# A change to a kernel

A Trainium2 kernel in Tile for eight cores. Each change is traced through the code before it is run; then its result is given, and at the end why.

## The inputs

From the reference program:

~~~python
D_MODEL = 2048
BATCH = 1
SEQ = 512
DEPTH = 1
CTX_LEN = 256
GRID_W = 64
ROPE_BASE = 10000.0
EPS = 1e-6
NEG = -1e30
BLOCK = 128
MLA_HEADS = 8
MLA_NOPE = 128
MLA_ROPE = 64
MLA_V = 128
MLA_Q_RANK = 512
MLA_KV_RANK = 512
MLA_WIDTH = MLA_HEADS * MLA_V
SWA_HEADS = 16
SWA_KV_HEADS = 4
SWA_GROUP = SWA_HEADS // SWA_KV_HEADS
SWA_HEAD_DIM = 64
SWA_WIDTH = SWA_HEADS * SWA_HEAD_DIM
SWA_KV_WIDTH = SWA_KV_HEADS * SWA_HEAD_DIM
WINDOW = 128
IN_SPLITS = (MLA_Q_RANK, MLA_KV_RANK, MLA_ROPE, MLA_WIDTH,
             SWA_WIDTH, SWA_KV_WIDTH, SWA_KV_WIDTH, SWA_WIDTH,
             D_MODEL, D_MODEL)
IN_WIDTH = 512 + 512 + 64 + 1024 + 1024 + 256 + 256 + 1024 + 2 * D_MODEL
kernel_name = "hybrid_mla_swa_sink_gated_dit_block"
_drawn_inputs = setup_float32
def setup_float32(seed: int = 0) -> dict:
    key = jax.random.key(0)
    ks = jax.random.split(key, 20)
    D = D_MODEL
    def nrm(k, shape, fan_in):
        return jax.random.normal(k, shape, jnp.float32) * (fan_in ** -0.5)
    return {
        "x": jax.random.normal(ks[0], (BATCH, SEQ, D), jnp.float32),
        "c": jax.random.normal(ks[1], (BATCH, D), jnp.float32),
        "ctx": jax.random.normal(ks[2], (BATCH, CTX_LEN, D), jnp.float32),
        "c_ctx": jax.random.normal(ks[3], (D,), jnp.float32),
        "w_ada": nrm(ks[4], (DEPTH, D, 3 * D), D),
        "b_ada": 0.02 * jax.random.normal(ks[5], (DEPTH, 3 * D), jnp.float32),
        "norm_g": 1.0 + 0.02 * jax.random.normal(ks[6], (DEPTH, D), jnp.float32),
        "w_in": nrm(ks[7], (DEPTH, D, IN_WIDTH), D),
        "b_in": 0.02 * jax.random.normal(ks[8], (DEPTH, IN_WIDTH), jnp.float32),
        "q_norm_g": 1.0 + 0.02 * jax.random.normal(ks[9], (DEPTH, MLA_Q_RANK), jnp.float32),
        "kv_norm_g": 1.0 + 0.02 * jax.random.normal(ks[10], (DEPTH, MLA_KV_RANK), jnp.float32),
        "w_uq": nrm(ks[11], (DEPTH, MLA_Q_RANK, MLA_HEADS * (MLA_NOPE + MLA_ROPE)), MLA_Q_RANK),
        "w_ukv": nrm(ks[12], (DEPTH, MLA_KV_RANK, MLA_HEADS * (MLA_NOPE + MLA_V)), MLA_KV_RANK),
        "sink": jax.random.normal(ks[13], (DEPTH, SWA_HEADS), jnp.float32),
        "w_branch_a": nrm(ks[14], (DEPTH, MLA_WIDTH, D), MLA_WIDTH),
        "w_branch_b": nrm(ks[15], (DEPTH, SWA_WIDTH, D), SWA_WIDTH),
        "w_out": nrm(ks[16], (DEPTH, D, D), D),
        "final_g": 1.0 + 0.02 * jax.random.normal(ks[17], (D,), jnp.float32),
    }
def setup_float32(seed=0):
    import zlib
    import numpy as np
    out = dict(_drawn_inputs(seed))
    spreads = {}
    factors = {'b_ada': 5.177,
     'norm_g': 8.0,
     'b_in': 7.587,
     'q_norm_g': 8.0,
     'kv_norm_g': 8.0,
     'sink': 8.0,
     'final_g': 2.826}
    for name, (base, spread) in spreads.items():
        noise = np.random.default_rng([zlib.crc32(name.encode()), seed]).standard_normal(out[name].shape)
        drawn = base * np.exp(spread * noise) if base else spread * noise
        out[name] = __import__('jax').numpy.asarray(drawn.astype(out[name].dtype))
    for name, factor in factors.items():
        out[name] = (out[name] * factor).astype(out[name].dtype)
    return out
def setup_inputs():
    return {k: jnp.asarray(v).astype(jnp.bfloat16) for k, v in setup_float32(0).items()}
~~~

## The kernel

This version passes the check below.

~~~python
import numpy as np
import ml_dtypes
from concourse import mybir, bass
ALL = ("core_a", "core_b", "hbm")
G = [list(range(8))]
bf = mybir.dt.bfloat16
hf = mybir.dt.float16
f32 = mybir.dt.float32
AF = mybir.ActivationFunctionType
OP = mybir.AluOpType
AX = mybir.AxisListType
EPS = 1e-6
NP, KV = 2048, 512
def input_shard_spec():
    return {
        "x": (None, None, ALL),
        "ctx": (None, None, ALL),
        "norm_g": (None, ALL),
        "w_uq": (None, None, ALL),
        "w_ukv": (None, None, ALL),
        "sink": (None, ALL),
        "w_branch_a": (None, None, ALL),
        "w_branch_b": (None, None, ALL),
        "w_out": (None, None, ALL),
        "final_g": (ALL,),
    }
def _tables():
    n = np.arange(16, dtype=np.float32)
    inv = (10000.0 ** (-n / 16)).astype(np.float32)
    s = np.arange(512)
    pos = [(s // 64).astype(np.float32), (s % 64).astype(np.float32)]
    cos = np.zeros((128, 512), np.float32)
    sin = np.zeros((128, 512), np.float32)
    perm = np.zeros((128, 128), np.float32)
    for d in range(128):
        e = d % 64
        ang = pos[e // 32] * inv[e % 16]
        cos[d], sin[d] = np.cos(ang), np.sin(ang)
        if e % 32 < 16:
            perm[d + 16, d] = -1.0
        else:
            perm[d - 16, d] = 1.0
    q = np.arange(128)[:, None]
    k = np.arange(128)[None, :]
    mprev = np.where(k >= q, 0.0, -1e30)
    mnext = np.where(k <= q, 0.0, -1e30)
    cb = np.concatenate([np.eye(128), perm, mprev, mnext], axis=1).astype(ml_dtypes.bfloat16)
    rows = [t[:64].T.reshape(4, 128, 64).transpose(1, 0, 2) for t in (cos, sin)]
    sgn = np.where(np.arange(64) % 32 < 16, -1.0, 1.0).astype(np.float32)
    mix = np.concatenate([cos[:64], sin[:64]], axis=0)
    first = np.concatenate([mix, rows[0].reshape(128, 256), (rows[1] * sgn).reshape(128, 256)], axis=1)
    return first.astype(np.float16), np.concatenate([cos, sin], axis=1).astype(np.float16), cb
def kernel(tc, ins, outs):
    nc = tc.nc
    out = outs[0]
    rt_np, cs_np, cb_np = _tables()
    rt_d = nc.inline_tensor(rt_np, name="rt_tab")
    cs_d = nc.inline_tensor(cs_np, name="cs_tab")
    cb_d = nc.inline_tensor(cb_np, name="cb_tab")
    pid = nc.sync.partition_id()
    pidv = nc.vector.partition_id()
    w_in, b_in, w_ada, b_ada = ins["w_in"], ins["b_in"], ins["w_ada"], ins["b_ada"]
    V, S, T, P = nc.vector, nc.scalar, nc.tensor, nc.gpsimd
    with (
        tc.sbuf_pool(name="sb", bufs=1) as sb,
        tc.sbuf_pool(name="wk", bufs=2) as wk,
        tc.psum_pool(name="pa", bufs=3) as pa,
        tc.psum_pool(name="ps", bufs=2) as psS,
        tc.psum_pool(name="pt", bufs=1) as pt,
        tc.manual_schedule(),
    ):
        xs = sb.tile([128, 6, 256], bf, name="xs")
        CT = sb.tile([32, 128], bf, name="CT")
        VA = sb.tile([8, 128], bf, name="VA")
        VT = sb.tile([16, 128], bf, name="VT")
        cb = sb.tile([128, 512], bf, name="cb")
        wad = [sb.tile([128, 16, 256], bf, tag="wad%d" % i, name="wad%d" % i) for i in range(3)]
        bB = sb.tile([128, 72], bf, name="bB")
        def ld_ada(s, k0, k1):
            nc.sync.dma_start(
                out=wad[s][:, k0:k1, :],
                in_=w_ada[0, k0 * 128:k1 * 128, bass.ds(pid * 256 + s * 2048, 256)].rearrange("(k p) c -> p k c", p=128))
        def ld_win(t, off, n):
            nc.sync.dma_start(out=t, in_=w_in[0, :, bass.ds(pid * n + off, n)].rearrange("(k p) c -> p k c", p=128))
        def vcol(row, src, n):
            nc.sync.dma_start(out=VT[row - 8:row - 8 + n, :], in_=src)
        ones = sb.tile([128, 128], bf, name="ones")
        mhalf = sb.tile([128, 12], f32, name="mhalf")
        V.memset(mhalf[:], -0.5)
        V.memset(ones[:], 1.0)
        warm = sb.tile([1, 4], f32, name="warm")
        nc.sync.dma_start(out=xs[:, 0:4, :], in_=ins["x"][0].rearrange("(t p) c -> p t c", p=128))
        nc.sync.dma_start(out=cb[:], in_=cb_d[:])
        nc.scalar.dma_start(out=xs[:, 4:6, :], in_=ins["ctx"][0].rearrange("(t p) c -> p t c", p=128))
        nc.scalar.dma_start(out=CT[0:16, :], in_=ins["c"][0].rearrange("(k p) -> k p", p=128))
        nc.scalar.dma_start(out=CT[16:32, :], in_=ins["c_ctx"][:].rearrange("(k p) -> k p", p=128))
        S.activation(warm[:], mhalf[0:1, 0:4], AF.Tanh)
        ld_ada(1, 0, 8)
        ld_ada(0, 0, 8)
        nc.sync.dma_start(out=VA[0:2, :], in_=ins["norm_g"][0].rearrange("(k p) -> k p", p=128))
        nc.sync.dma_start(
            out=VA[2:8, :], in_=b_ada[0].rearrange("(s c) -> s c", s=3)[:, bass.ds(pid * 256, 256)].rearrange("s (k p) -> s k p", p=128))
        identb, perm, mprev, mnext = (cb[:, i * 128:(i + 1) * 128] for i in range(4))
        idh = sb.tile([128, 128], hf, name="idh")
        ident = idh[:]
        wA = sb.tile([128, 16, 128], bf, name="wA")
        wB = sb.tile([128, 16, 72], bf, name="wB")
        wQ = sb.tile([128, 16, 128], bf, name="wQ", tag="wq0")
        wGA = sb.tile([128, 16, 128], bf, name="wGA", tag="wq1")
        wGB = sb.tile([128, 16, 128], bf, name="wGB", tag="wgb")
        wMA = sb.tile([128, 16, 256], bf, name="wMA")
        wMB = sb.tile([128, 16, 256], bf, name="wMB")
        cst = sb.tile([128, 1024], hf, name="cst")
        rtab = sb.tile([128, 1024], hf, name="rtab")
        mixT = rtab[:, 0:512]
        cosR, sinR = (rtab[:, a:a + 256].rearrange("p (t c) -> p t c", t=4) for a in (512, 768))
        cosT, sinT = cst[:, 0:512], cst[:, 512:1024]
        wuq = sb.tile([128, 4, 256], bf, name="wuq")
        wukv = sb.tile([128, 4, 256], bf, name="wukv")
        fgb = sb.tile([128, 256], bf, name="fgb")
        skb = sb.tile([128, 2], bf, name="skb")
        ssx = sb.tile([128, 6], f32, name="ssx")
        SX = sb.tile([128, 8, 6], f32, name="SX")
        hT = sb.tile([128, 6, 2, 128], hf, name="hT")
        H = sb.tile([128, 6, 8, 2, 128], hf, name="H")
        cg = sb.tile([128, 768], hf, name="cg")
        CGM = sb.tile([128, 8192], hf, name="CGM")
        CG1 = CGM[:, 0:4096].rearrange("p (r c) -> p r c", r=8)
        CG2 = CGM[:, 4096:6144].rearrange("p (r c) -> p r c", r=8)
        cs = sb.tile([128, 6], f32, name="cs")
        CS = sb.tile([128, 2, 8, 4], f32, name="CS")
        bkp = sb.tile([128, 6, 8], hf, name="bkp")
        BKP = sb.tile([128, 8, 6, 8], hf, name="BKP")
        bkv = sb.tile([128, 6, 64], hf, name="bkv")
        BKV = sb.tile([128, 8, 6, 64], hf, name="BKV")
        hb = sb.tile([128, 512], bf, name="hb")
        HB = sb.tile([128, 2, 8, 256], bf, name="HB")
        ha = sb.tile([128, 512], bf, name="ha")
        HA = sb.tile([128, 8, 512], bf, name="HA")
        mg = sb.tile([128, 4, 2, 128], bf, name="mg")
        MG = CGM[:].bitcast(bf).rearrange("p (h r i c) -> p h r i c", h=4, r=8, i=2)
        YGf = [t[:].rearrange(pat).bitcast(f32)[:, 0:8 * 131].rearrange("p (r c) -> p r c", r=8)
               for t, pat in ((wMA, "p k c -> p (k c)"), (wMB, "p k c -> p (k c)"), (wad[2], "p k c -> p (k c)"))]
        YGf += [t.rearrange("p r c -> p (r c)").bitcast(f32)[:, 0:8 * n].rearrange("p (r c) -> p r c", r=8) for t, n in ((HB[:, 0], 64), (HA[:], 67))]
        YG = [t.bitcast(bf) for t in YGf]
        YS = [t[:, :, 128:131] for t in YGf[0:3]] + [YGf[4][:, :, 64:67]]
        ygs = sb.tile([128, 2, 131], f32, name="ygs")
        shared = [wMA, wMB, wad[2], SX, H, CGM, CS, BKP, BKV, HB, HA]
        with tc.collective(replica_groups=G, shared_outs=[t[:] for t in shared], sems=24) as cc:
            sem_i = iter(cc.sems)
            def bcast(pairs, pats):
                sem = next(sem_i)
                inc = 0
                for (dst, src), pat in zip(pairs, pats):
                    inc += cc.remote_dma_broadcast_einops(dst, src, remote_sem=sem, repeat=pat, exact_deps=False)
                cc.wait_inc(sem, inc, acquire=[d for d, _ in pairs])
            def after_here(*tiles):
                for t in tiles:
                    P.memset(t, 0.0)
            for t in range(6):
                j = wk.tile([128, 256], bf, tag="junk%d" % (t in (3, 5)), bufs=1)
                if t in (3, 5):
                    S.activation(j[:], xs[:, t, :], AF.Square, accum_out=ssx[:, t:t + 1])
                else:
                    V.scalar_tensor_tensor(j[:], xs[:, t, :], 1.0, xs[:, t, :], OP.mult, OP.mult, accum_out=ssx[:, t:t + 1])
            bcast([(SX[:], ssx[:])], ["R p c -> S p R c"])
            after_here(wad[1][0:1, 8, 0:1])
            for k0, k1 in ((8, 14), (14, 16)):
                ld_ada(1, k0, k1)
                ld_ada(0, k0, k1)
            ld_win(wA[:], 0, 128)
            vcol(16, ins["q_norm_g"][0].rearrange("(k p) -> k p", p=128), 4)
            vcol(20, ins["kv_norm_g"][0].rearrange("(k p) -> k p", p=128), 4)
            vcol(8, b_in[0, bass.ds(pid * 128, 128)].rearrange("(k p) -> k p", p=128), 1)
            vcol(9, b_in[0, 1088:3136].rearrange("(s c) -> s c", s=2)[:, bass.ds(pid * 128, 128)], 2)
            vcol(11, b_in[0, bass.ds(pid * 128 + 3648, 128)].rearrange("(k p) -> k p", p=128), 1)
            vcol(12, b_in[0, 4672:8768].rearrange("(s c) -> s c", s=2)[:, bass.ds(pid * 256, 256)].rearrange("s (k p) -> s k p", p=128), 4)
            th = sb.tile([32, 128], f32, name="th")
            sc = sb.tile([32, 128], f32, name="sc")
            scb = sb.tile([32, 128], hf, name="scb")
            S.activation(th[:], CT[:], AF.Tanh, scale=0.5)
            V.tensor_copy(idh[:], identb)
            V.scalar_tensor_tensor(sc[:], th[:], 1.0, CT[:], OP.add, OP.mult)
            V.tensor_scalar(scb[:], sc[:], 0.5, None, OP.mult)
            tp = pt.tile([128, 1024], hf, tag="tr")
            tpb = tp[:, 64:128].bitcast(bf)
            T.transpose(tp[:, 0:32], scb[:], ident[0:32, 0:32])
            sT = sb.tile([128, 2, 16], hf, name="sT")
            V.tensor_copy(sT[:], tp[:, 0:32].rearrange("p (a k) -> p a k", a=2))
            def acc_tile(name):
                return pa.tile([128, 512], f32, tag="acc", bufs=2, name=name)
            def out_tile(name, dt=f32):
                return pa.tile([128, 2048 // (4 if dt == f32 else 2)], dt, tag="aO", bufs=1, name=name)
            xT = [psS.tile([128, 1024], f32, tag="S", name="xT%d" % i) for i in range(2)]
            ad = [pa.tile([128, 512], f32, tag="acc" if i < 2 else "aO", bufs=2 if i < 2 else 1, name="ad%d" % i) for i in range(3)]
            ad.append(pt.tile([128, 512], f32, tag="tr", name="ad3"))
            va = sb.tile([128, 8], f32, name="va")
            vt0 = sb.tile([128, 2], f32, name="vt0")
            tva = xT[0][:, 768:896].bitcast(bf)
            def ada(k0, k1):
                for k in range(k0, k1):
                    for s in range(2):
                        for i in range(2):
                            T.matmul(ad[2 * s + i][:, 0:2], lhsT=wad[s][:, k, i * 128:(i + 1) * 128], rhs=sT[:, :, k], start=(k == 0), stop=(k == 15))
            ada(0, 8)
            def warm_up(n):
                for _ in range(n):
                    T.matmul(xT[1][:, 768:1024], lhsT=identb, rhs=cb[:, 0:256], start=True, stop=True)
            warm_up(2)
            sxs = sb.tile([128, 6], f32, name="sxs")
            V.tensor_reduce(sxs[:], SX[:].rearrange("p r c -> p c r"), AX.X, OP.add)
            V.tensor_scalar(sxs[:], sxs[:], 1.0 / NP, EPS, OP.mult, OP.add)
            rsx = sb.tile([128, 6], f32, name="rsx")
            P.tensor_tensor(rsx[:], sxs[:], mhalf[:, 0:6], OP.pow)
            dg = sb.tile([128, 6, 128], hf, name="dg", tag="xn")
            for t in range(6):
                V.tensor_scalar(dg[:, t, :], ident, rsx[:, t:t + 1], None, OP.mult)
                for i in range(2):
                    T.matmul(xT[i][:, t * 128:(t + 1) * 128], lhsT=xs[:, t, i * 128:(i + 1) * 128], rhs=dg[:, t, :], start=True, stop=True)
            T.transpose(tva[:, 0:8], VA[:], identb[0:8, 0:8])
            V.tensor_copy(va[:], tva[:, 0:8])
            V.tensor_scalar(vt0[:], va[:, 4:6], 1.0, None, OP.add)
            ada(8, 16)
            Gs = sb.tile([128, 2, 2], f32, name="Gs")
            Sh = sb.tile([128, 2, 2], f32, name="Sh")
            for i in range(2):
                V.tensor_scalar(Gs[:, i, :], ad[2 + i][:, 0:2], vt0[:, i:i + 1], va[:, i:i + 1], OP.add, OP.mult)
                S.activation(Sh[:, i, :], ad[i][:, 0:2], AF.Identity, bias=va[:, 2 + i:3 + i])
            def ld_wMA(k0, k1):
                nc.sync.dma_start(
                    out=wMA[:, k0:k1, :],
                    in_=w_in[0, k0 * 128:k1 * 128, bass.ds(pid * 256 + 4672, 256)].rearrange("(k p) c -> p k c", p=128))
            for t0, t1 in ((0, 1), (1, 2), (2, 3), (3, 4), (4, 6)):
                a = 0 if t0 < 4 else 1
                if t0 == 4:
                    after_here(wMA[0:1, 4, 0:1])
                    ld_wMA(4, 8)
                    ld_wMA(8, 16)
                for i in range(2):
                    src = xT[i][:, t0 * 128:t1 * 128].rearrange("p (t c) -> p t c", c=128)
                    if i == 0:
                        V.tensor_scalar(hT[:, t0:t1, i, :], src, Gs[:, i, a:a + 1], Sh[:, i, a:a + 1], OP.mult, OP.add)
                    else:
                        S.activation(hT[:, t0:t1, i, :], src, AF.Identity, scale=Gs[:, i, a:a + 1], bias=Sh[:, i, a:a + 1])
                bcast([(H[:, t], hT[:, t]) for t in range(t0, t1)], ["R p i c -> S p R i c"] * (t1 - t0))
                if t0 == 0:
                    V.memset(wMA[0:1, 0, 0:1], 0.0)
                    ld_wMA(0, 4)
            after_here(wB[0:1, 0, 0:1])
            ld_win(wB[:, :, 0:64], 3136, 64)
            ld_win(wB[:, :, 64:72], 1024, 8)
            nc.sync.dma_start(out=bB[:, 0:64], in_=b_in[0:1, bass.ds(pid * 64 + 3136, 64)].to_broadcast([128, 64]))
            nc.sync.dma_start(out=bB[:, 64:72], in_=b_in[0:1, bass.ds(pid * 8 + 1024, 8)].to_broadcast([128, 8]))
            wps = acc_tile("wps")
            for _ in range(7):
                T.matmul(wps[:], lhsT=identb, rhs=cb[:], start=True, stop=True)
            tv = pt.tile([128, 1024], bf, tag="tr", name="tv")
            vt = sb.tile([128, 24], f32, name="vt")
            gown = sb.tile([128, 1], f32, name="gown")
            hm = sb.tile([128, 8], f32, name="hm")
            T.transpose(tv[:, 0:16], VT[:], identb[0:16, 0:16])
            V.tensor_copy(vt[:, 8:24], tv[:, 0:16])
            V.tensor_copy(gown[:], vt[:, bass.ds(pidv + 16, 1)])
            V.tensor_scalar(hm[:], vt[:, 8:16], 0.5, None, OP.mult)
            sq = sb.tile([128, 768], bf, name="sq")
            def lat_mm(t0, t1, ps):
                for k in range(16):
                    T.matmul(ps, lhsT=wA[:, k, :], rhs=H[:, t0:t1, k // 2, k % 2, :], start=(k == 0), stop=(k == 15))
                sl = slice(t0 * 128, t1 * 128)
                V.tensor_scalar(cg[:, sl], ps, vt[:, 8:9], gown[:], OP.add, OP.mult)
                S.activation(sq[:, sl], ps, AF.Square, bias=vt[:, 8:9])
            def lat_send(c0, c1):
                pss = pt.tile([128, 512], f32, tag="tr", name="pss")
                for t in range(c0, c1):
                    T.matmul(pss[:, t:t + 1], lhsT=sq[:, t * 128:(t + 1) * 128], rhs=ones[:, 0:1], start=True, stop=True)
                V.tensor_copy(cs[:, c0:c1], pss[:, c0:c1])
                gdst, h = (CG1, 0) if c0 == 0 else (CG2, 1)
                bcast([(gdst, cg[:, c0 * 128:c1 * 128]), (CS[:, h, :, 0:c1 - c0], cs[:, c0:c1])], ["R p c -> S p R c"] * 2)
            tm = sb.tile([128, 4, 512], bf, name="tm")
            def mgate(j, k0, k1, halves=(0, 1)):
                for k in range(k0, k1):
                    for h in halves:
                        T.matmul(pm[j][:, h * 512:h * 512 + 256], lhsT=wMA[:, k, j * 128:(j + 1) * 128], rhs=H[:, 2 * h:2 * h + 2, k // 2, k % 2, :],
                                 start=(k == 0), stop=(k == 15))
            def mgate_done(j):
                S.activation(tm[:, j, :].rearrange("p (h c) -> p h c", h=2), pm[j][:].rearrange("p (h c) -> p h c", h=2)[:, :, 0:256],
                             AF.Tanh, bias=hm[:, 4 + j:5 + j], scale=0.5)
            def kv_mm(t0, t1):
                for t in range(t0, t1):
                    o = psb[:, t * 72:(t + 1) * 72]
                    for k in range(16):
                        T.matmul(o, lhsT=H[:, t, k // 2, k % 2, :], rhs=wB[:, k, :], start=(k == 0), stop=(k == 15))
            pm = [psS.tile([128, 1024], f32, tag="S", name="pm%d" % j) for j in range(2)]
            def lat(t0, t1):
                pl = acc_tile("pl%d" % t0)
                lat_mm(t0, t1, pl[:, 0:(t1 - t0) * 128])
            lat(0, 1)
            lat(1, 2)
            mgate(0, 0, 4, (0,))
            lat(2, 3)
            mgate(1, 0, 4, (0,))
            lat(3, 4)
            mgate(0, 0, 4, (1,))
            lat_send(0, 4)
            after_here(wuq[0:1, 0, 0:1], wukv[0:1, 0, 0:1], rtab[0:1, 0:1])
            nc.sync.dma_start(out=wuq[:, :, 0:192], in_=ins["w_uq"][0].rearrange("(k p) c -> p k c", p=128))
            nc.sync.dma_start(out=wukv[:], in_=ins["w_ukv"][0].rearrange("(k p) c -> p k c", p=128))
            nc.sync.dma_start(out=rtab[:], in_=rt_d[:])
            mgate(1, 0, 4, (1,))
            mgate(0, 4, 8)
            mgate(1, 4, 8)
            mgate(0, 8, 12)
            psb = out_tile("psb")
            lat(4, 6)
            kv_mm(0, 6)
            bb = bB[:].unsqueeze(1).to_broadcast([128, 6, 72])
            pb6 = psb[:, 0:432].rearrange("p (t c) -> p t c", t=6)
            V.tensor_tensor(bkp[:], pb6[:, :, 64:72], bb[:, :, 64:72], OP.add)
            lat_send(4, 6)
            bcast([(BKP[:], bkp[:])], ["R p t c -> S p R t c"])
            V.tensor_tensor(bkv[:], pb6[:, :, 0:64], bb[:, :, 0:64], OP.add)
            bcast([(BKV[:], bkv[:])], ["R p t c -> S p R t c"])
            mgate(0, 12, 16)
            mgate_done(0)
            mgate(1, 8, 16)
            mgate_done(1)
            wbr = sb.tile([128, 16, 256], bf, tag="wad0", name="wbr")
            wbb, wba = wbr[:, 0:8, :], wbr[:, 8:16, :]
            wo = sb.tile([128, 16, 256], bf, tag="wad1", name="wo")
            after_here(wQ[0:1, 0, 0:1])
            ld_win(wQ[:], 2112, 128)
            ld_win(wGA[:], 1088, 128)
            nc.sync.dma_start(out=cst[:], in_=cs_d[:])
            nc.sync.dma_start(out=skb[:], in_=ins["sink"][0:1, :].to_broadcast([128, 2]))
            ld_win(wGB[:], 3648, 128)
            ld_ada(2, 0, 16)
            nc.sync.dma_start(out=wo[:], in_=ins["w_out"][0].rearrange("(k p) c -> p k c", p=128))
            ld_win(wMB[:], 6720, 256)
            nc.sync.dma_start(out=wba, in_=ins["w_branch_a"][0].rearrange("(k p) c -> p k c", p=128))
            nc.sync.dma_start(out=wbb, in_=ins["w_branch_b"][0].rearrange("(k p) c -> p k c", p=128))
            nc.sync.dma_start(out=fgb[:], in_=ins["final_g"][:].unsqueeze(0).to_broadcast([128, 256]))
            ga = sb.tile([128, 512], bf, name="ga")
            gb = sb.tile([128, 512], bf, name="gb")
            qraw = sb.tile([128, 512], hf, name="qraw")
            gbc = sb.tile([128, 256], hf, name="gbc")
            def ev_gate(g, col):
                def ev(ps):
                    t = wk.tile([128, 512], hf, tag="gt", name="gt")
                    z = wk.tile([128, 512], bf, tag="gz", name="gz")
                    S.activation(t[:], ps[:], AF.Tanh, bias=hm[:, col - 8:col - 7], scale=0.5)
                    S.activation(z[:], ps[:], AF.Identity, bias=hm[:, col - 8:col - 7], scale=0.5)
                    w = wk.tile([128, 512], f32, tag="gw", bufs=1, name="gw")
                    P.tensor_tensor(w[:], t[:], z[:], OP.mult)
                    P.tensor_tensor(g[:], w[:], z[:], OP.add)
                return ev
            def ev_q(ps):
                S.activation(qraw[:], ps[:], AF.Identity, bias=vt[:, 10:11])
            def ev_m(j):
                def ev(ps):
                    S.activation(tm[:, j, :], ps[:], AF.Tanh, bias=hm[:, 4 + j:5 + j], scale=0.5)
                return ev
            gT = sb.tile([128, 2], f32, name="gT")
            dgg = sb.tile([128, 2, 128], hf, name="dgg")
            def filler():
                for name, w, c0, ev in (("q", wQ, 0, ev_q), ("ga", wGA, 0, ev_gate(ga, 9)), ("gb", wGB, 0, ev_gate(gb, 11)),
                                        ("mb0", wMB, 0, ev_m(2)), ("mb1", wMB, 128, ev_m(3))):
                    ps = acc_tile("f" + name)
                    for k in range(16):
                        T.matmul(ps[:], lhsT=w[:, k, c0:c0 + 128], rhs=H[:, 0:4, k // 2, k % 2, :], start=(k == 0), stop=(k == 15))
                        if k < 15:
                            yield None
                    ev(ps)
                    yield name
            def out_gate():
                ps = pt.tile([128, 512], f32, tag="tr", name="pg")
                for i in range(2):
                    for k in range(16):
                        T.matmul(ps[:, i:i + 1], lhsT=wad[2][:, k, i * 128:(i + 1) * 128], rhs=sT[:, 0, k:k + 1], start=(k == 0), stop=(k == 15))
                for i in range(2):
                    V.tensor_scalar(gT[:, i:i + 1], ps[:, i:i + 1], va[:, 6 + i:7 + i], 0.5, OP.add, OP.mult)
                    V.tensor_scalar(dgg[:, i, :], ident, gT[:, i:i + 1], None, OP.mult)
            def gate_wo(ps):
                T.matmul(ps, lhsT=ones[:], rhs=dgg[:].rearrange("p i c -> p (i c)"), start=True, stop=True)
                yield
                V.tensor_copy(gbc[:], ps)
                for k in range(0, 16, 4):
                    P.tensor_tensor(wo[:, k:k + 4, :], wo[:, k:k + 4, :], gbc[:].unsqueeze(1).to_broadcast([128, 4, 256]), OP.mult)
                yield
            fgen = filler()
            done = set()
            def fill(n):
                for _ in range(n):
                    r = next(fgen, "end")
                    if r:
                        done.add(r)
            def fill_until(name):
                while name not in done and "end" not in done:
                    fill(1)
            def rope(dsts, raw):
                ps = acc_tile("rps")
                T.matmul(ps[:], lhsT=perm, rhs=raw, start=True, stop=True)
                t1 = wk.tile([128, 512], hf, tag="rope1", name="t1")
                t2 = wk.tile([128, 512], hf, tag="rope2", name="t2")
                V.tensor_tensor(t1[:], raw, cosT, OP.mult)
                V.tensor_tensor(t2[:], ps[:], sinT, OP.mult)
                for dst, a, b in dsts:
                    V.tensor_tensor(dst, t1[a:b, :], t2[a:b, :], OP.add)
            swap = [lambda ap, h=h: ap.rearrange("p t (b h c) -> p t b h c", b=2, h=2)[:, :, :, h, :] for h in range(2)]
            def rope_rows(dst, raw):
                t1 = wk.tile([128, 4, 64], hf, tag="rr1", bufs=1, name="rr1")
                t2 = wk.tile([128, 4, 64], hf, tag="rr2", bufs=1, name="rr2")
                V.tensor_tensor(t1[:], raw[:, 0:4, :], cosR, OP.mult)
                for h in range(2):
                    V.tensor_tensor(swap[h](t2[:]), swap[1 - h](raw[:, 0:4, :]), swap[h](sinR), OP.mult)
                for c in (0, 64):
                    V.tensor_tensor(dst[:, 0:4, c:c + 64], t1[:], t2[:], OP.add)
                    V.tensor_copy(dst[:, 4:6, c:c + 64], raw[:, 4:6, :])
            wr, wx = (wuq[:, :, c:c + 64].rearrange("p k (b h c) -> p k b h c", b=2, h=2) for c in (128, 192))
            V.tensor_scalar(wx[:, :, :, 0, :], wr[:, :, :, 1, :], -1.0, None, OP.mult)
            V.tensor_copy(wx[:, :, :, 1, :], wr[:, :, :, 0, :])
            css = sb.tile([128, 2, 6], f32, name="css")
            rc = sb.tile([128, 2, 6], f32, name="rc")
            for h, (c0, c1) in enumerate(((0, 4), (4, 6))):
                V.tensor_reduce(css[:, :, c0:c1], CS[:, h, :, 0:c1 - c0].rearrange("p (a r) c -> p a c r", a=2), AX.X, OP.add)
                V.tensor_scalar(css[:, :, c0:c1], css[:, :, c0:c1], 1.0 / KV, EPS, OP.mult, OP.add)
                P.tensor_tensor(rc[:, :, c0:c1], css[:, :, c0:c1], mhalf[:, 0:2 * (c1 - c0)].rearrange("p (a c) -> p a c", a=2), OP.pow)
            qsc = sb.tile([128, 4], f32, name="qsc")
            nqsc = sb.tile([128, 4], f32, name="nqsc")
            qn = sb.tile([128, 512], hf, name="qn")
            qr = sb.tile([128, 512], hf, name="qr")
            kv = sb.tile([128, 6, 256], hf, name="kv", tag="xn")
            kT = sb.tile([128, 768], hf, name="kT")
            kp = sb.tile([128, 6, 128], hf, name="kp")
            kraw = sb.tile([128, 6, 64], hf, name="kraw")
            kpT = sb.tile([128, 768], hf, name="kpT")
            def mla_kv(t0, t1):
                for t in range(t0, t1):
                    ps = acc_tile("kvp") if t % 2 else psS.tile([128, 512], f32, tag="S", name="kvp")
                    o = ps[:, 0:256]
                    src = CG1[:, :, t * 128:(t + 1) * 128] if t < 4 else CG2[:, :, (t - 4) * 128:(t - 3) * 128]
                    for k in range(4):
                        T.matmul(o, lhsT=src[:, 4 + k, :], rhs=wukv[:, k, :], start=(k == 0), stop=(k == 3))
                    if t % 2:
                        V.tensor_scalar(kv[:, t, :], o, rc[:, 1, t:t + 1], None, OP.mult)
                    else:
                        S.activation(kv[:, t, :], o, AF.Copy, scale=rc[:, 1, t:t + 1])
            V.tensor_copy(kraw[:].rearrange("p t (r c) -> p t r c", r=8), BKP[:].rearrange("p r t c -> p t r c"))
            rope_rows(kp, kraw)
            psq = acc_tile("psq")
            for k in range(4):
                T.matmul(psq[:], lhsT=wuq[:, k, 128:256], rhs=CG1[:, k, :], start=(k == 0), stop=(k == 3))
            V.tensor_tensor(qr[:], psq[:], mixT, OP.mult)
            psn = acc_tile("psn")
            for k in range(4):
                T.matmul(psn[:], lhsT=wuq[:, k, 0:128], rhs=CG1[:, k, :], start=(k == 0), stop=(k == 3))
            S.copy(qn[:], psn[:])
            tp = pt.tile([128, 1024], hf, tag="tr")
            for t in range(6):
                T.transpose(tp[:, t * 128:(t + 1) * 128], kp[:, t, :], ident)
            S.copy(kpT[:], tp[:, 0:768])
            mla_kv(0, 2)
            V.tensor_scalar(qsc[:], rc[:, 0, 0:4], 192.0 ** -0.5, None, OP.mult)
            V.tensor_scalar(nqsc[:], qsc[:], -1.0, None, OP.mult)
            mla_kv(2, 4)
            mla_kv(4, 6)
            tp = pt.tile([128, 1024], hf, tag="tr")
            fill(4)
            for t in range(6):
                T.transpose(tp[:, t * 128:(t + 1) * 128], kv[:, t, 0:128], ident)
            V.tensor_copy(kT[:, 0:384], tp[:, 0:384])
            S.copy(kT[:, 384:768], tp[:, 384:768])
            fill(4)
            def flip(p, n, eng, side=None):
                tp = pt.tile([128, 1024], hf, tag="tr", name="tp")
                for j in range(n // 128):
                    T.transpose(tp[:, j * 128:(j + 1) * 128], p[:, j * 128:(j + 1) * 128], ident)
                if side:
                    more = side(tp[:, 512:1024])
                    next(more)
                pT = wk.tile([128, 768], hf, tag="pT", bufs=3, name="pT")
                if eng is S:
                    S.copy(pT[:, 0:n], tp[:, 0:n])
                else:
                    V.tensor_copy(pT[:, 0:n], tp[:, 0:n])
                if side:
                    next(more)
                return pT
            Oa = sb.tile([128, 512], hf, name="Oa")
            Ob = sb.tile([128, 512], hf, name="Ob")
            acc = {}
            def mla_scores(b):
                Sp = psS.tile([128, 1024], f32, tag="S", name="Sp")
                bs = slice(b * 128, (b + 1) * 128)
                for c0, c1 in ((0, 512), (512, 768)):
                    T.matmul(Sp[:, c0:c1], lhsT=qn[:, bs], rhs=kT[:, c0:c1], start=True, stop=False)
                    T.matmul(Sp[:, c0:c1], lhsT=qr[:, bs], rhs=kpT[:, c0:c1], start=False, stop=True)
                st = wk.tile([128, 4], f32, tag="st", bufs=6, name="st")
                V.tensor_reduce(st[:, 0:1], Sp[:, 0:768], AX.X, OP.max)
                V.tensor_scalar(st[:, 1:2], st[:, 0:1], nqsc[:, b:b + 1], None, OP.mult)
                p = wk.tile([128, 768], hf, tag="p", bufs=3, name="p")
                S.activation(p[:], Sp[:, 0:768], AF.Exp, bias=st[:, 1:2], scale=qsc[:, b:b + 1], accum_out=st[:, 2:3])
                return p, 768, st
            def mla_values(b, pT, st):
                if b == 0:
                    acc["a"] = out_tile("mlo")
                po = acc["a"]
                bs = slice(b * 128, (b + 1) * 128)
                for t in range(6):
                    T.matmul(po[:, bs], lhsT=pT[:, t * 128:(t + 1) * 128], rhs=kv[:, t, 128:256], start=(t == 0), stop=(t == 5))
                V.reciprocal(st[:, 3:4], st[:, 2:3])
                V.tensor_scalar(Oa[:, bs], po[:, bs], st[:, 3:4], None, OP.mult)
            def win_tiles(b):
                return [t for t in (b - 1, b, b + 1) if 0 <= t < 4]
            def swa_scores(b, h):
                tiles = win_tiles(b)
                nw = len(tiles) * 128
                n = nw + 256
                Sp = psS.tile([128, 1024], f32, tag="S", name="Sw")
                q_ = qs[:, h, b * 128:(b + 1) * 128]
                T.matmul(Sp[:, 0:nw], lhsT=q_, rhs=ksT[:, tiles[0] * 128:tiles[0] * 128 + nw], start=True, stop=False)
                for mt, m in ((b - 1, mprev), (b + 1, mnext)):
                    if mt in tiles:
                        o = (mt - tiles[0]) * 128
                        last = mt == b + 1 or b == 3
                        T.matmul(Sp[:, o:o + 128], lhsT=identb, rhs=m, start=False, stop=last)
                if nw == 256:
                    T.matmul(Sp[:, 256:512], lhsT=q_, rhs=ksT[:, 512:768], start=True, stop=True)
                else:
                    T.matmul(Sp[:, 384:512], lhsT=q_, rhs=ksT[:, 512:640], start=True, stop=True)
                    T.matmul(Sp[:, 512:640], lhsT=q_, rhs=ksT[:, 640:768], start=True, stop=True)
                T.matmul(Sp[:, n:n + 1], lhsT=ones[:], rhs=skc[:, h:h + 1], start=True, stop=True)
                st = wk.tile([128, 4], f32, tag="st", bufs=6, name="st")
                V.tensor_reduce(st[:, 0:1], Sp[:, 0:n + 1], AX.X, OP.max)
                V.tensor_scalar(st[:, 1:2], st[:, 0:1], -0.125, None, OP.mult)
                p = wk.tile([128, 768], hf, tag="p", bufs=3, name="pw")
                S.activation(p[:, 0:n + 1], Sp[:, 0:n + 1], AF.Exp, bias=st[:, 1:2], scale=0.125, accum_out=st[:, 2:3])
                return p, n, st
            def swa_values(b, h, pT, st):
                if (b, h) == (0, 0):
                    acc["b"] = out_tile("swo")
                sl = slice(b * 128 + h * 64, b * 128 + (h + 1) * 64)
                o = acc["b"][:, sl]
                vt_ = win_tiles(b) + [4, 5]
                for j, t in enumerate(vt_):
                    T.matmul(o, lhsT=pT[:, j * 128:(j + 1) * 128], rhs=vS[:, t, :], start=(j == 0), stop=(j == len(vt_) - 1))
                V.reciprocal(st[:, 3:4], st[:, 2:3])
                S.activation(Ob[:, sl], o, AF.Copy, scale=st[:, 3:4])
            def heads_out(O, g, dst, tp, b0, b1):
                for b in range(b0, b1):
                    T.transpose(tp[:, (b - b0) * 128:(b - b0 + 1) * 128], O[:, b * 128:(b + 1) * 128], ident)
                yield
                bs = slice(b0 * 128, b1 * 128)
                V.tensor_tensor(dst[:, bs], tp[:, 0:(b1 - b0) * 128], g[:, bs], OP.mult)
                yield
            def swa_out(tp, h):
                yield from heads_out(Ob, gb, hb, tp, 2 * h, 2 * h + 2)
            def send_hb(h):
                bcast([(HB[:, h], hb[:, h * 256:(h + 1) * 256])], ["R p c -> S p R c"])
            grp = pidv // 2
            kk = sb.tile([128, 6, 128], hf, name="kk")
            vS = sb.tile([128, 6, 64], hf, name="vS")
            qs = sb.tile([128, 2, 512], hf, name="qs")
            P.memset(qs[64:128, 0, :], 0.0)
            P.memset(qs[0:64, 1, :], 0.0)
            skc = sb.tile([128, 2], bf, name="skc")
            ksT = sb.tile([128, 768], hf, name="ksT")
            def step_0():
                V.memset(skc[:], 0.0)
                V.tensor_scalar(skc[0:1, :], skb[0:1, :], 8.0, None, OP.mult)
                rope_rows(kk, BKV[:, bass.ds(grp, 1), :, :].squeeze(1))
                V.tensor_copy(vS[:], BKV[:, bass.ds(grp + 4, 1), :, :].squeeze(1))
            def step_1():
                tp = pt.tile([128, 1024], hf, tag="tr", name="tkk")
                for t in range(6):
                    T.transpose(tp[:, t * 128:(t + 1) * 128], kk[:, t, :], ident)
                S.copy(ksT[:], tp[:, 0:768])
            def step_3():
                fill_until("q")
                rope([(qs[0:64, 0, :], 0, 64), (qs[64:128, 1, :], 64, 128)], qraw[:])
            def step_7():
                fill_until("ga")
                for _ in heads_out(Oa, ga, ha, out_tile("to", hf), 0, 4):
                    pass
                bcast([(HA[:], ha[:])], ["R p c -> S p R c"])
            units = [(mla_scores, mla_values, (b,)) for b in range(4)]
            units += [(swa_scores, swa_values, (b, h)) for b in range(4) for h in range(2)]
            extra = {0: step_0, 1: step_1, 2: step_3, 7: step_7}
            early = {5: out_gate}
            sides = {5: lambda tp: gate_wo(tp.bitcast(f32)), 10: lambda tp: swa_out(tp, 0)}
            sc_, fl_ = {}, {}
            for u in range(len(units) + 3):
                if u < len(units):
                    sc_[u] = units[u][0](*units[u][2])
                if u in early:
                    early[u]()
                n = 3 if u < 5 else 2
                fill(n)
                if u in extra:
                    extra[u]()
                fill(n)
                if 0 <= u - 2 < len(units):
                    fl_[u - 2] = flip(*sc_[u - 2][0:2], S if u - 2 < 2 else V, sides.get(u - 2))
                    if u - 2 == 10:
                        send_hb(0)
                if 0 <= u - 3 < len(units):
                    units[u - 3][1](*units[u - 3][2], fl_[u - 3], sc_[u - 3][2])
            fill(2)
            for _ in swa_out(out_tile("to", hf), 1):
                pass
            send_hb(1)
            fill_until("mb1")
            u_ = sb.tile([128, 2, 512], f32, name="u_")
            for ct in range(2):
                pA = acc_tile("pA")
                for k in range(8):
                    T.matmul(pA[:], lhsT=wba[:, k, ct * 128:(ct + 1) * 128], rhs=HA[:, k, :], start=(k == 0), stop=(k == 7))
                V.scalar_tensor_tensor(u_[:, ct, :], tm[:, ct, :], 1.0, pA[:], OP.add, OP.mult)
            for t in YS[2:]:
                V.memset(t, EPS / 8)
            V.memset(ygs[:, :, 130:131], EPS / 8)
            for qd in range(4):
                qs_ = slice(qd * 128, (qd + 1) * 128)
                pB = out_tile("pB") if qd % 3 == 0 else acc_tile("pB")
                for ct in range(2):
                    for k in range(8):
                        T.matmul(pB[:, ct * 128:(ct + 1) * 128], lhsT=wbb[:, k, ct * 128:(ct + 1) * 128], rhs=HB[:, qd // 2, k, qd % 2 * 128:qd % 2 * 128 + 128],
                                 start=(k == 0), stop=(k == 7))
                w_ = wk.tile([128, 2, 128], f32, tag="mw", name="mw")
                V.scalar_tensor_tensor(w_[:], tm[:, 2:4, qs_], 1.0, pB[:, 0:256].rearrange("p (i c) -> p i c", i=2), OP.add, OP.mult)
                V.tensor_tensor(mg[:, qd], w_[:], u_[:, :, qs_], OP.add)
                bcast([(MG[:, qd], mg[:, qd])], ["R p i c -> S p R i c"])
            fill_until("end")
            S.activation(warm[:], mhalf[0:1, 0:4], AF.Sqrt, scale=-1.0)
            def to_root(*bufs):
                sems = [next(sem_i) for _ in bufs]
                for arm in tc.SwitchCoreId([mybir.EngineType.Pool]):
                    for b, sem in zip(bufs, sems) if arm.logical % 8 else ():
                        inc = cc.remote_dma_broadcast_einops(b, b[:, 0], remote_sem=sem, repeat="R p c -> S p R c", exact_deps=False)
                        assert inc == 16
                for b, sem in zip(bufs, sems):
                    cc.wait_inc(sem, 14, acquire=[b])
            f = sb.tile([128, 4, 4], f32, name="f")
            def rstd(rt):
                V.tensor_reduce(f[:, rt, 0:1], YS[rt], AX.XY, OP.add)
                S.activation(f[:, rt, 1:2], f[:, rt, 0:1], AF.Sqrt)
                V.reciprocal(f[:, rt, 2:3], f[:, rt, 1:2])
            def finish(rt):
                o = sb.tile([128, 8, 256], bf, tag=("wq0", "wq1", "wad0", "wgb")[rt], name="o%d" % rt)
                if rt < 3:
                    V.tensor_scalar(o[:, 0:6, :], YG[rt][:, 0:6, 0:256], f[:, rt, 2:3], None, OP.mult)
                    S.activation(o[:, 6:8, :], YG[rt][:, 6:8, 0:256], AF.Copy, scale=f[:, rt, 2:3])
                else:
                    V.tensor_scalar(o[:, :, 0:128], YG[3][:], f[:, rt, 2:3], None, OP.mult)
                    V.tensor_scalar(o[:, 4:8, 128:256], YG[4][:, 4:8, 0:128], f[:, rt, 2:3], None, OP.mult)
                    S.activation(o[:, 0:4, 128:256], YG[4][:, 0:4, 0:128], AF.Copy, scale=f[:, rt, 2:3])
                with tc.If(pid == 0):
                    nc.sync.dma_start(out=out[0, rt * 128:(rt + 1) * 128, :], in_=o[:].rearrange("p r c -> p (r c)"))
            for rt in range(4):
                for h in range(2):
                    pO = psS.tile([128, 512], f32, tag="S", name="pO") if h else acc_tile("pO")
                    o_, cols = pO[:, 0:128], slice(h * 128, (h + 1) * 128)
                    last = rt == 3
                    if last:
                        T.matmul(o_, lhsT=identb, rhs=xs[:, rt, cols], start=True, stop=False)
                    for k in range(16):
                        T.matmul(o_, lhsT=MG[:, rt, k // 2, k % 2, :], rhs=wo[:, k, cols], start=(k == 0 and not last), stop=(k == 15))
                    if not last:
                        y = wk.tile([128, 128], f32, tag="y%d" % h, bufs=2, name="y")
                        V.tensor_tensor(y[:], o_, xs[:, rt, cols], OP.add)
                        o_ = y[:]
                    if last and h == 0:
                        rstd(1)
                    j = wk.tile([128, 128], bf, tag="junk%d" % h, bufs=1, name="j")
                    own = ygs[:, rt, :] if rt < 2 else YGf[rt + (h if last else 0)][:, 0, :]
                    ssq = ygs[:, rt, 128:131] if rt < 2 else YS[rt][:, 0, :]
                    S.activation(j[:], o_, AF.Square, scale=NP ** -0.5, accum_out=ssq[:, h:h + 1])
                    V.tensor_tensor(own.bitcast(bf)[:, 0:128] if last else own.bitcast(bf)[:, cols], o_, fgb[:, cols], OP.mult)
                    if last and h == 0:
                        finish(1)
                    if rt == 2 and h == 0:
                        rstd(0)
                if rt < 2:
                    bcast([(YGf[rt], ygs[:, rt])], ["R p c -> S p R c"])
                if rt == 2:
                    finish(0)
            to_root(*YGf[2:])
            for rt in range(2, 4):
                rstd(rt)
                finish(rt)
~~~

## The check

Each version is built for the chip and then run in the instruction-level simulator with its race detector on. The run must end, and the outputs must be finite and agree with the reference within bounds. A version can fail by a data race, a semaphore race, a deadlock, NaN or inf, wrong values, a read of memory that it has not written, or a refusal by the build. The simulator fills memory that was never written with NaN and refuses most reads of bytes that still belong to an earlier tile. Tile gives a tile its slot at its first write; tiles of one tag take their slots in the order in which the code first writes them, while other ready work may be reordered; a deadlock over slots is found when the kernel is built.

## Change 1, to the kernel above

~~~diff
--- before.py
+++ after.py
@@ -139,14 +139,14 @@
         HA = sb.tile([128, 8, 512], bf, name="HA")
         mg = sb.tile([128, 4, 2, 128], bf, name="mg")
         MG = CGM[:].bitcast(bf).rearrange("p (h r i c) -> p h r i c", h=4, r=8, i=2)
-        YGf = [t[:].rearrange(pat).bitcast(f32)[:, 0:8 * 131].rearrange("p (r c) -> p r c", r=8)
-               for t, pat in ((wMA, "p k c -> p (k c)"), (wMB, "p k c -> p (k c)"), (wad[2], "p k c -> p (k c)"))]
-        YGf += [t.rearrange("p r c -> p (r c)").bitcast(f32)[:, 0:8 * n].rearrange("p (r c) -> p r c", r=8) for t, n in ((HB[:, 0], 64), (HA[:], 67))]
-        YG = [t.bitcast(bf) for t in YGf]
-        YS = [t[:, :, 128:131] for t in YGf[0:3]] + [YGf[4][:, :, 64:67]]
+        CA = 192
+        YGa, YGb = ([t[:].rearrange(pat).bitcast(f32)[:, o:o + 8 * n].rearrange("p (r c) -> p r c", r=8)
+                     for t, pat in ((wMA, "p k c -> p (k c)"), (wMB, "p k c -> p (k c)"), (wad[2], "p k c -> p (k c)"), (H, "p t r i c -> p (t r i c)"))]
+                    for o, n in ((0, CA // 2), (4 * CA, (256 - CA) // 2 + 3)))
+        YS = [t[:, :, (256 - CA) // 2:] for t in YGb]
         ygs = sb.tile([128, 2, 131], f32, name="ygs")
         shared = [wMA, wMB, wad[2], SX, H, CGM, CS, BKP, BKV, HB, HA]
-        with tc.collective(replica_groups=G, shared_outs=[t[:] for t in shared], sems=24) as cc:
+        with tc.collective(replica_groups=G, shared_outs=[t[:] for t in shared], sems=30) as cc:
             sem_i = iter(cc.sems)
             def bcast(pairs, pats):
                 sem = next(sem_i)
@@ -610,17 +610,19 @@
             send_hb(1)
             fill_until("mb1")
             u_ = sb.tile([128, 2, 512], f32, name="u_")
-            for ct in range(2):
-                pA = acc_tile("pA")
-                for k in range(8):
-                    T.matmul(pA[:], lhsT=wba[:, k, ct * 128:(ct + 1) * 128], rhs=HA[:, k, :], start=(k == 0), stop=(k == 7))
-                V.scalar_tensor_tensor(u_[:, ct, :], tm[:, ct, :], 1.0, pA[:], OP.add, OP.mult)
             for t in YS[2:]:
                 V.memset(t, EPS / 8)
             V.memset(ygs[:, :, 130:131], EPS / 8)
-            for qd in range(4):
+            def branch_a(h):
+                rows = slice(h * 256, (h + 1) * 256)
+                pA = acc_tile("pA")
+                for ct in range(2):
+                    for k in range(8):
+                        T.matmul(pA[:, ct * 256:(ct + 1) * 256], lhsT=wba[:, k, ct * 128:(ct + 1) * 128], rhs=HA[:, k, rows], start=(k == 0), stop=(k == 7))
+                V.scalar_tensor_tensor(u_[:, :, rows], tm[:, 0:2, rows], 1.0, pA[:].rearrange("p (i c) -> p i c", i=2), OP.add, OP.mult)
+            def merge(qd):
                 qs_ = slice(qd * 128, (qd + 1) * 128)
-                pB = out_tile("pB") if qd % 3 == 0 else acc_tile("pB")
+                pB = psS.tile([128, 512], f32, tag="S", name="pB") if qd == 1 else out_tile("pB")
                 for ct in range(2):
                     for k in range(8):
                         T.matmul(pB[:, ct * 128:(ct + 1) * 128], lhsT=wbb[:, k, ct * 128:(ct + 1) * 128], rhs=HB[:, qd // 2, k, qd % 2 * 128:qd % 2 * 128 + 128],
@@ -629,8 +631,27 @@
                 V.scalar_tensor_tensor(w_[:], tm[:, 2:4, qs_], 1.0, pB[:, 0:256].rearrange("p (i c) -> p i c", i=2), OP.add, OP.mult)
                 V.tensor_tensor(mg[:, qd], w_[:], u_[:, :, qs_], OP.add)
                 bcast([(MG[:, qd], mg[:, qd])], ["R p i c -> S p R i c"])
-            fill_until("end")
             S.activation(warm[:], mhalf[0:1, 0:4], AF.Sqrt, scale=-1.0)
+            def project(rt, last):
+                for h, (c0, c1) in enumerate(((0, CA), (CA, 256))):
+                    n, cols = c1 - c0, slice(c0, c1)
+                    pO = psS.tile([128, 512], f32, tag="S", name="pO") if h else acc_tile("pO")
+                    o_ = pO[:, 0:n]
+                    if last:
+                        T.matmul(o_, lhsT=identb, rhs=xs[:, rt, cols], start=True, stop=False)
+                    for k in range(16):
+                        T.matmul(o_, lhsT=MG[:, rt, k // 2, k % 2, :], rhs=wo[:, k, cols], start=(k == 0 and not last), stop=(k == 15))
+                    if not last:
+                        y = wk.tile([128, n], f32, tag="y%d" % h, bufs=2, name="y")
+                        V.tensor_tensor(y[:], o_, xs[:, rt, cols], OP.add)
+                        o_ = y[:]
+                    own, ssq = ((ygs[:, rt, 0:CA // 2], ygs[:, rt, CA // 2:128]), ygs[:, rt, 128:131]) if rt < 2 else ((YGa[rt][:, 0], YGb[rt][:, 0]), YS[rt][:, 0])
+                    j = wk.tile([128, n], bf, tag="junk%d" % h, bufs=1, name="j")
+                    S.activation(j[:], o_, AF.Square, scale=NP ** -0.5, accum_out=ssq[:, h:h + 1])
+                    V.tensor_tensor(own[h].bitcast(bf)[:, 0:n], o_, fgb[:, cols], OP.mult)
+                    if rt < 2:
+                        bcast([((YGa, YGb)[h][rt], ygs[:, rt, 0:CA // 2] if h == 0 else ygs[:, rt, CA // 2:131])], ["R p c -> S p R c"])
+                    yield
             def to_root(*bufs):
                 sems = [next(sem_i) for _ in bufs]
                 for arm in tc.SwitchCoreId([mybir.EngineType.Pool]):
@@ -646,44 +667,35 @@
                 V.reciprocal(f[:, rt, 2:3], f[:, rt, 1:2])
             def finish(rt):
                 o = sb.tile([128, 8, 256], bf, tag=("wq0", "wq1", "wad0", "wgb")[rt], name="o%d" % rt)
-                if rt < 3:
-                    V.tensor_scalar(o[:, 0:6, :], YG[rt][:, 0:6, 0:256], f[:, rt, 2:3], None, OP.mult)
-                    S.activation(o[:, 6:8, :], YG[rt][:, 6:8, 0:256], AF.Copy, scale=f[:, rt, 2:3])
-                else:
-                    V.tensor_scalar(o[:, :, 0:128], YG[3][:], f[:, rt, 2:3], None, OP.mult)
-                    V.tensor_scalar(o[:, 4:8, 128:256], YG[4][:, 4:8, 0:128], f[:, rt, 2:3], None, OP.mult)
-                    S.activation(o[:, 0:4, 128:256], YG[4][:, 0:4, 0:128], AF.Copy, scale=f[:, rt, 2:3])
+                parts = ((0, 3), (3, 8)) if rt == 3 else ((0, 8),)
+                for r0, r1 in parts:
+                    V.tensor_scalar(o[:, r0:r1, 0:CA], YGa[rt][:, r0:r1].bitcast(bf), f[:, rt, 2:3], None, OP.mult)
+                    S.activation(o[:, r0:r1, CA:256], YGb[rt][:, r0:r1].bitcast(bf)[:, :, 0:256 - CA], AF.Copy, scale=f[:, rt, 2:3])
                 with tc.If(pid == 0):
-                    nc.sync.dma_start(out=out[0, rt * 128:(rt + 1) * 128, :], in_=o[:].rearrange("p r c -> p (r c)"))
-            for rt in range(4):
-                for h in range(2):
-                    pO = psS.tile([128, 512], f32, tag="S", name="pO") if h else acc_tile("pO")
-                    o_, cols = pO[:, 0:128], slice(h * 128, (h + 1) * 128)
-                    last = rt == 3
-                    if last:
-                        T.matmul(o_, lhsT=identb, rhs=xs[:, rt, cols], start=True, stop=False)
-                    for k in range(16):
-                        T.matmul(o_, lhsT=MG[:, rt, k // 2, k % 2, :], rhs=wo[:, k, cols], start=(k == 0 and not last), stop=(k == 15))
-                    if not last:
-                        y = wk.tile([128, 128], f32, tag="y%d" % h, bufs=2, name="y")
-                        V.tensor_tensor(y[:], o_, xs[:, rt, cols], OP.add)
-                        o_ = y[:]
-                    if last and h == 0:
-                        rstd(1)
-                    j = wk.tile([128, 128], bf, tag="junk%d" % h, bufs=1, name="j")
-                    own = ygs[:, rt, :] if rt < 2 else YGf[rt + (h if last else 0)][:, 0, :]
-                    ssq = ygs[:, rt, 128:131] if rt < 2 else YS[rt][:, 0, :]
-                    S.activation(j[:], o_, AF.Square, scale=NP ** -0.5, accum_out=ssq[:, h:h + 1])
-                    V.tensor_tensor(own.bitcast(bf)[:, 0:128] if last else own.bitcast(bf)[:, cols], o_, fgb[:, cols], OP.mult)
-                    if last and h == 0:
-                        finish(1)
-                    if rt == 2 and h == 0:
-                        rstd(0)
-                if rt < 2:
-                    bcast([(YGf[rt], ygs[:, rt])], ["R p c -> S p R c"])
-                if rt == 2:
-                    finish(0)
-            to_root(*YGf[2:])
+                    for r0, r1 in parts:
+                        nc.sync.dma_start(out=out[0, rt * 128:(rt + 1) * 128, r0 * 256:r1 * 256], in_=o[:, r0:r1, :].rearrange("p r c -> p (r c)"))
+            branch_a(0)
+            merge(0)
+            merge(1)
+            branch_a(1)
+            merge(2)
+            for _ in project(0, False):
+                pass
+            merge(3)
+            rstd(0)
+            for _ in project(1, False):
+                pass
+            finish(0)
+            y2, y3 = project(2, False), project(3, True)
+            next(y2)
+            rstd(1)
+            next(y2)
+            finish(1)
+            next(y3)
+            rstd(2)
+            next(y3)
+            to_root(YGa[2], YGb[2], YGa[3], YGb[3])
             for rt in range(2, 4):
-                rstd(rt)
+                if rt == 3:
+                    rstd(rt)
                 finish(rt)
~~~

### Trace

1. The hunks in order.
 - `YGf`, `YG` become `YGa`, `YGb` over wMA, wMB, wad[2] and now H, split at `CA = 192`. HB and HA are no longer reused. `YS` is the tail of `YGb`. `sems=24` becomes 30.
 - The branch-A loop becomes `branch_a(h)` over 256 rows, and the qd loop becomes `merge(qd)`, with pB in tag "aO" except qd 1 in tag "S". `fill_until("end")` goes.
 - `project(rt, last)` is a generator with column pieces 192 and 64, and it broadcasts each piece for rt 0 and 1.
 - `finish` scales both pieces, with two row parts for rt 3.
 - The tail calls these by hand. `rstd(2)` moves in front of `to_root`, and the final loop calls `rstd` only for rt 3.

2. Shapes. `YGa` takes f32 words 0 to 768 (8*96). `YGb` starts at 4*192 = 768 and takes 8*35 = 280, so it ends at 1048. wMA, wMB and wad[2] hold 2048 words each and H holds 6144. ygs has 131 columns: 0:96 for piece 0, 96:128 for piece 1, 128:131 for sums. `YS = t[:, :, 32:]` has three columns, matching `ygs[:, :, 130:131]` as the third. `own[h].bitcast(bf)[:, 0:n]` is 192 of 192, then 64 of 64 (or of 70 for `YGb`). Every width fits.

3. Is the semaphore count enough? Taken from `sem_i`: SX 1, H 5, lat_send 2, BKP 1, BKV 1, HA 1, HB 2, MG 4 make 17. `project(0)` and `project(1)` add 2 each, giving 21, and `to_root` with four buffers gives 25. Thirty cover it, each semaphore serving one exchange.

4. H as a landing buffer: can a remote row reach core 0's H while core 0 still reads it? The last reader is filler "mb1", finished by `fill_until("mb1")`. Its result is `tm[:, 3]`, which `merge` reads to form mg. A sender sends into H only after `project(3, True)`, which needs MG pieces from core 0, and those depend on tm. So H reads precede the send. The memset of `YS[3]` is a local write that waits for those matmuls; it stands on V before the mg operations.

5. wMA and wMB receive `YGa[0]`, `YGb[0]` and `YGa[1]`, `YGb[1]`. Their last matmuls feed tm (mgate 0, 1 and mb0, mb1), and every core's mg depends on all four tm rows. A peer's project(0) needs MG[0] from each core, so its send follows those reads. In `project`, `ygs[:, rt, 0:96]` goes out after piece 0, while the sums sit in 128 and 129 and leave with piece 1, after both `accum_out` writes. The EPS column 130 is written by the V memset beforehand.

6. PSUM. "acc" has two one-bank slots, "S" two of two banks, "aO" one and "tr" one: eight banks. `branch_a` runs two groups in one bank one after the other. Group ct 1 begins with start=True when ct 0 has its final sum; the Trainium skill's page "PSUM — Partial Sum Buffer" says this clears bits over the bank, not data, and nothing adds to ct 0 again. pB at qd 0, 2, 3 uses the single "aO" slot, released by the `w_` operation of the previous merge. project uses acc for piece 0 and S for piece 1, each read before the next use of its tag requires it. No cycle appears.

7. Pool tags: "y0" grows from 512 to 768 bytes per buffer and "y1" shrinks to 256, so the sum is unchanged. "junk0" needs 384 of its 512 bytes. `o2` still takes "wad0" after `merge(3)` reads wbb. `fill_until("end")` had nothing left after "mb1", the last filler, except exhausting the generator.

8. Call order of the tail: `branch_a(0)`, `merge(0)`, `merge(1)`, `branch_a(1)`, `merge(2)`. Rows 0:256 of u_ are written by `branch_a(0)` before merges 0 and 1, rows 256:512 by `branch_a(1)` before merges 2 and 3. `rstd(0)` follows the rt 0 broadcasts with their `cc.wait_inc(..., acquire=...)`, and `rstd(1)` follows those of rt 1. Both statistics read all eight slots after an acquire.

9. Does `rstd(2)` also stand behind an acquire? The calls run: `next(y2)`, `rstd(1)`, `next(y2)`, `finish(1)`, `next(y3)`, `rstd(2)`, `next(y3)`, `to_root(YGa[2], YGb[2], YGa[3], YGb[3])`. For rt 2 `project` broadcasts nothing, since `if rt < 2:` is false. Thus the only transfer of the rt 2 sums is in `to_root`, whose `cc.wait_inc(sem, 14, acquire=[b])` comes later than `rstd(2)`. The final loop has `if rt == 3: rstd(rt)`, so the value is never recomputed.

10. What does core 0 read in `V.tensor_reduce(f[:, 2, 0:1], YS[2], AX.XY, OP.add)`? Slot 0 holds its own two sums and EPS/8. Slots 1 to 7 hold the memset's EPS/8 in every column, unless remote bytes have landed. With none landed the mean square is about one eighth of the right one, so rows 256 to 383 come out about sqrt(8) = 2.8 times too large. No NaN follows, because the memset filled every column.

11. Can a peer write those bytes during that read? Core k, k = 1 to 7, executes `cc.remote_dma_broadcast_einops(b, b[:, 0], ...)` with b = `YGb[2]` once its y3 is finished. Its last need from core 0 is MG[3], sent in `merge(3)`, long before core 0's `rstd(2)`. Nothing core 0 sends after `rstd(2)` is awaited by core k. On core 0 the semaphore is waited on only after the read. So the remote write to slot k of `YGb[2]` and core 0's V read of it have no ordering in either direction. The Trainium skill's "DMA: Bandwidth & Descriptors" states that a kernel author's ordering is the completion semaphore, and here that wait is behind the read. These are two unordered accesses on every schedule.

12. Remaining place: `finish(2)` and `finish(3)` read `YGa`, `YGb` after `to_root` waits, and `rstd(3)` does too. `finish(3)` splits ranks 0:3 and 3:8, covering all eight, and its DMA column ranges 0:768 and 768:2048 match. These close.

13. Weighing. One fault stands: `rstd(2)` was hoisted over the exchange that delivers its operand. It has two faces, an unordered remote write against a local read of `YS[2]`, and stale sums giving wrong rows 256 to 383. The access pair is met while the kernel runs, before outputs are compared, and with the detector on it is expected to be reported first. Should the detector not follow remote writes against local reads, wrong values would be the result. The forecast is a data race.

Verdict before the run: it fails with a data race (chance of passing: 3 in 100).

### Result

The version failed with a data race.

~~~text
concourse.bass_interp.WorkerRaceCondition: Worker process crashed during simulation: 1 (exit code 1), 2 (exit code 1), 3 (exit code 1), 4 (exit code 1), 5 (exit code 1), 6 (exit code 1)
Worker 1 raised bass_rust.RaceCondition: Multi-core race on wad2_122: prior op issued by core 0, current op issued by core 5 (detected on core 0)
WRITE(wad2_122) without proper synchronization with prior op READ(wad2_122) which is core 0 DVE instruction #166, but this WRITE is only synchronized with core 0 DVE instructions through #156.
Prior Instruction I-1589 : DVE TensorReduce out=[dt.float32@f_1287_set+8:[[16, 128], [1, 1]]] in=[dt.float32@wad2_122_set+800:[[2048, 128], [35, 8], [1, 3]]] op=AluOpType.add axis=AxisListType.XY  update:S[DVE_88]+=2 layer=timed_kernel
Current Instruction I-1627 :  PL RemoteDMABroadcastHostgenTriggerAnt wait:S[Activation_88]>=64 out=[dt.float32@wad2_122_set+768:[[2048, 128], [1, 280]]] in=[dt.float32@wad2_122_set+768:[[2048, 128], [1, 35]]] contiguous_bytes=140 remote_sem=123 remote_sem_name=collective_22_88 local_sem_update=SyncUpdate(sync_type='semaphore', id=145, ant_name='DMAHOSTGEN2_88', update_mode='sem-add-imm', update_value=16, update_reg=None) src_stride_d=0 src_stride_i=262144 src_stride_j=0 dst_stride_s=140 dst_stride_i=262144 dst_stride_j=0 dim_i=128 dim_j=1 dst_shared=False cce=0 cce_dtype=0 replica_group_size=8 [cut]
Prior Instruction Traceback:
File "kernel.py", line 695, in kernel
rstd(2)
File "kernel.py", line 665, in rstd
V.tensor_reduce(f[:, rt, 0:1], YS[rt], AX.XY, OP.add)
Current Instruction Traceback:
File "kernel.py", line 697, in kernel
to_root(YGa[2], YGb[2], YGa[3], YGb[3])
File "kernel.py", lin
~~~

## Trying a fix

Steps 9 to 11 found this fault. Prior Instruction I-1589 is core 0's `rstd(2)` read of wad2_122 at +800; Current Instruction I-1627 is core 5's `to_root` send into +768, ordered only behind DVE #156, not #166. The read belongs after `to_root`, whose acquire orders it.

~~~diff
--- before.py
+++ after.py
@@ -693,7 +693,7 @@
             finish(1)
             next(y3)
-            rstd(2)
             next(y3)
             to_root(YGa[2], YGb[2], YGa[3], YGb[3])
+            rstd(2)
             for rt in range(2, 4):
                 if rt == 3:
~~~

The reduction over `YS[2]` now follows the declared count of 14 on `YGb[2]`, so every peer's write precedes it and all eight sums are present. `finish(2)` still finds `f[:, 2, 2:3]` computed. No tile or semaphore is added: 25 of 30 are drawn. The main remaining risk is a second fault hidden in the reuse of H or in the PSUM order; the orderings through mg and MG appear to close both. Chance of passing: 88 in 100.

The patched version passed the check.

The pass confirms that the read behind the acquire of `YGb[2]` closes the race; it does not show the timing of other schedules, and the patched version was not run on a chip. The patch cures the fault and adds no surplus order. It gives up the early `rstd(2)`, between the two pieces of `y3`. Another place to mend is the exchange: the rt 2 buffers could be sent before that point.

## Why change 1 failed

The deciding rule is a settled one: `cc.wait_inc`, as called here, holds nothing itself, and later accesses of the `acquire=` buffers wait for its count. A read issued earlier does not. In the first kernel `rstd(rt)` for rt 2 stood after `to_root(*YGf[2:])`, which protected it.

On a chip. The early read waits for no peer's rt 2 sums, so it can be harmed too (not run): where they have not landed, the value with which `finish(2)` scales takes EPS/8 in their place.

The trace in hindsight. Step 9 decided it, and the patched version bears it out.

Step 11's "Its last need from core 0 is MG[3]" is false: core k's second rt 2 Square stands behind `rstd(1)`'s Sqrt on in-order ScalarE, and `rstd(1)` waits for core 0's project(1) sums, sent after `merge(3)`. That too precedes `rstd(2)`, so the race stands. Its "once its y3 is finished" is unsupported for `YGb[2]`, whose source is written by y2.

Step 6's "released by the `w_` operation of the previous merge" fails for qd 0, where `swa_out`'s "to" tile held the slot, and for qd 2, where it was merge(0). Step 1's "two row parts for rt 3" is misnamed: `parts` splits the rank axis, that is the output's columns, as step 12 says.

The detector doubt in step 13 is settled by the first result; step 10's wrong values were not seen in a run.

To carry over. When a statistic is moved ahead of an exchange, check that the exchange's `acquire=` on the buffer it reads still comes before that read in the code.
